# A change to a kernel

A Trainium2 kernel in raw Bass. Each change is traced through the code before it is run; then its result is given, and at the end why.

## The inputs

From the reference program:

~~~python
D_MODEL = 1024
BATCH = 1
SEQ = 512
DEPTH = 1
MIX_A = D_MODEL // 2
MIX_B = D_MODEL - MIX_A
CHUNK = 128
A_GROUPS = 4
A_GROUP_DIM = MIX_A // A_GROUPS
B_HEAD_DIM = 64
B_HEADS = MIX_B // B_HEAD_DIM
LORA_W = 64
LORA_A = 64
LORA_G = 160
RWKV_COLS = 3 * MIX_B + LORA_W + LORA_A + LORA_G
IN_COLS = 2 * MIX_A + RWKV_COLS
FFN_HIDDEN = ((8 * D_MODEL + 3 * 256 - 1) // (3 * 256)) * 256
ALPHA = (2 * DEPTH) ** 0.25
BETA = (8 * DEPTH) ** -0.25
LN_EPS = 1e-5
GN_EPS = 64e-5
D_MIX = D_MODEL
D_NSA = D_MIX // 2
D_CONV = D_MIX - D_NSA
HEAD_DIM = 64
N_HEADS = D_NSA // HEAD_DIM
N_KV = 2
REP = N_HEADS // N_KV
KV_W = N_KV * HEAD_DIM
N_GATES = 3 * N_HEADS
D_IN = D_NSA + 6 * KV_W + N_GATES + 3 * D_CONV
L_CMP = 32
S_CMP = 16
L_SLC = 64
N_SEL = 16
WINDOW = 512
Q_BLOCK = 128
CMP_HIDDEN = 256
CONV_W = 3
D_FF = 2816
N_BUCKETS = 32
MAX_DIST = 128
RMS_EPS = 1e-6
NEG = -1e30
FORCE_BONUS = 1e4
_drawn_inputs = setup_inputs
def setup_inputs(seed=0):
    out = dict(first_inputs(seed))
    for name, value in second_inputs(seed + 1).items():
        if name != "x":
            out[name + "_2"] = value
    return out
def setup_inputs(seed=0):
    import zlib
    import numpy as np
    out = dict(_drawn_inputs(seed))
    spreads = {}
    factors = {'b_ada': 2.867,
     'sg_ln_g': 8.0,
     'sg_ln_b': 38.459,
     'b_s': 4.264,
     'w_up': 7.739,
     'a0': 8.0,
     'k_k': 36.487,
     'k_a': 8.0,
     'lnx_g': 8.0,
     'lnx_b': 40.588,
     'pe_cmp_k_2': 3.769}
    for name, (base, spread) in spreads.items():
        noise = np.random.default_rng([zlib.crc32(name.encode()), seed]).standard_normal(out[name].shape)
        drawn = base * np.exp(spread * noise) if base else spread * noise
        out[name] = jnp.asarray(drawn.astype(out[name].dtype))
    for name, factor in factors.items():
        out[name] = (out[name] * factor).astype(out[name].dtype)
    return out
~~~

## The kernel

This version passes the check below. Parts that the changes do not touch are left out, as marked.

~~~python
import math
import numpy as np
import concourse.bass as bass
from concourse import mybir
F32 = mybir.dt.float32
F32R = mybir.dt.float32r
ACT = mybir.ActivationFunctionType
ALU = mybir.AluOpType
AX_X = mybir.AxisListType.X
P = 128
SEQ = 512
TT = SEQ // P
DM = 1024
KC = DM // P
MIX = 512
PAIRS = MIX // P
HD = 64
# ... lines 18 to 24 left out
N_HEADS, N_KV, REP = 8, 2, 4
L_CMP, S_CMP = 32, 16
N_CMP = (SEQ - L_CMP) // S_CMP + 1
CMP_HID = 256
CMP_W = 32
# ... lines 30 to 44 left out
def shape_constants():
    c = np.zeros((P, N_CONST), np.float32)
    p, f = np.arange(P)[:, None], np.arange(P)[None, :]
    def put(name, v):
        at, n = CONSTS[name]
# ... lines 50 to 55 left out
    half = (j // 16) == (i // 16)
    put("mask_s", np.concatenate([j <= i, (j < i) & half, j <= i, j < i], 1))
    put("mask_de", np.concatenate([(j > i) & half, (j > i) & ~half], 1))
# ... lines 59 to 69 left out
def weight_units():
# ... lines 71 to 73 left out
    win = [("lora0", ((lora, 256),)), ("lora1", ((lora + 160, 128),))]
    win += [(f"k{j}", ((base + MIX + 256 * j, 256),)) for j in range(2)]
    win += [(f"r{j}", ((base + 256 * j, 256),)) for j in range(2)]
    win += [(f"v{j}", ((base + 2 * MIX + 256 * j, 256),)) for j in range(2)]
    win += [(f"pv{j}", ((MIX + 256 * j, 256),)) for j in range(2)]
    win += [(f"pu{j}", ((256 * j, 256),)) for j in range(2)]
    ada = [(f"ada1_{k}", "w_ada", k * P, 1, ((3 * DM, 2 * DM),)) for k in range(KC)]
    ada += [(f"ada2_{k}", "w_ada", k * P, 1, ((2 * DM, DM), (5 * DM, DM))) for k in range(KC)]
    units += [(name, "w_in", 0, KC, ranges) for name, ranges in win] + ada
    units += [(f"out1_{n}", "w_out", 2 * n * P, 2, ((0, DM),)) for n in range(4)]
    for m in range(FT):
        units.append((f"up1_{m}", "w_ffn_in", 0, KC, ((m * P, P), (FFN + m * P, P))))
    for n in range(FT // 2):
        units.append((f"down1_{n}", "w_ffn_out", 2 * n * P, 2, ((0, DM),)))
    kv = MIX
    win2 = [("cmp", ((kv, 256),))]
    win2 += [(f"q{j}", tuple((HD * h, HD) for h in (2 * j, 2 * j + REP, 2 * j + 1, 2 * j + 1 + REP))) for j in range(2)]
    win2 += [("slc", ((kv + 256, 256),)), ("win", ((kv + 512, 256),)), ("gates", ((kv + 768, 24),))]
    for part, name in ((1, "cg"), (2, "xt"), (0, "bg")):
        win2 += [(f"{name}{j}", ((kv + 792 + part * MIX + 256 * j, 256),)) for j in range(2)]
    units += [(name, "w_in_2", 0, KC, ranges) for name, ranges in win2]
    units += [(f"out2_{n}", "w_out_2", 2 * ((n + 2) % 4) * P, 2, ((0, DM),)) for n in range(4)]
    units += [(f"up2_{m}", "w_ffn_up_2", 0, KC, ((m * P, P), (FFN + m * P, P))) for m in range(FT)]
    units += [(f"down2_{n}", "w_ffn_down_2", 2 * n * P, 2, ((0, DM),)) for n in range(FT // 2)]
    return units
UNITS = weight_units()
UNIT_AT = {u[0]: n for n, u in enumerate(UNITS)}
UNIT_SIZE = [u[3] * sum(w for _, w in u[4]) for u in UNITS]
# ... lines 102 to 107 left out
class Order:
    def __init__(self, eng, own):
        self.eng, self.own, self.count, self.last = eng, own, {}, None
    def done(self, ins, sem=None):
        sem = self.own if sem is None else sem
        self.count[sem.name] = self.count.get(sem.name, 0) + 1
        ins.then_inc(sem, 1)
        self.last = (sem, self.count[sem.name])
    def settle(self):
        self.eng.wait_ge(*self.last)
    def step(self, ins, sem=None):
        self.done(ins, sem)
        self.settle()
class Banks:
    def __init__(self):
        self.fills = [0] * 8
        self.drains = {"dve": [0] * 8, "act": [0] * 8}
        self.of = {}
        self.turn = 0
        self.shared = range(4, 8)
    def add(self, name, bank=None, dve=0, act=0, unit=None):
        if bank is None:
            bank = self.shared[self.turn % len(self.shared)]
            self.turn += 1
        before = {e: self.drains[e][bank] for e in self.drains}
        if unit is None:
            self.fills[bank] += 1
        self.drains["dve"][bank] += dve
        self.drains["act"][bank] += act
        after = {e: self.drains[e][bank] for e in self.drains}
        self.of[name] = (bank, self.fills[bank] if unit is None else SPLIT_AT[UNIT_AT[unit]] + 1, before, after,
                         unit is not None)
def plan_banks():
    b = Banks()
    turn = [0]
    def dense(name, drains):
        pair = 2 * (turn[0] % 2)
        turn[0] += 1
        for j, drain in enumerate(drains):
            b.add((name, j), pair + j, unit=name if j == len(drains) - 1 else None, **drain)
# ... lines 148 to 155 left out
    for name in ("lora0", "lora1", "k0", "k1", "r0", "r1", "v0", "v1"):
        dense(name, drains=[dict(dve=1, act=1)] * (1 if name == "lora1" else 2))
        if name == "lora0":
            b.add("bias", act=1)
        for step in EARLY.get(name, ()):
            plan_prep(b, *step)
    for name in ("pv0", "pv1", "pu0", "pu1"):
        dense(name, drains=[dict(act=1)] * 2)
        for step in EARLY.get(name, ()):
            plan_prep(b, *step)
    b.shared = range(8)
    for kind, *args in CHUNK_SCHEDULE:
        if kind == "stage":
            stage, p = args
            for name, drains in STAGE_BANKS[stage]:
                b.add((name[0], p, *name[1:]), **drains)
# ... lines 172 to 192 left out
    for m in range(FT):
        dense(f"up1_{m}", drains=[dict(act=1), dict(dve=1)])
    dense_rows("ff1", f"down1_{FT // 2 - 1}")
    plan_second(b, dense, dense_rows)
    return b.of
def plan_prep(b, p, part):
    for name, at, drain in (("z", 0, dict(act=1)), ("a", 0, dict(act=1)), ("kk", 6, dict(dve=1)),
                            ("bonus", 13, dict(dve=1)), ("g", 13, dict(act=1))):
# ... lines 201 to 207 left out
STAGE_BANKS = {
    "ta": ((("ta",), dict(act=1)), (("tv",), dict(act=1))),
    "s": tuple((("s", h), dict(dve=1)) for h in range(2)),
    "n": tuple((("n", h), dict(dve=1)) for h in range(2)),
    "mv": ((("mv",), dict(act=1)),),
    "q2": ((("q2",), dict(act=1)),),
    "q4": ((("q4",), dict(dve=2)), (("d4",), dict(act=1))),
    "r2": ((("r2",), dict(dve=1)), (("d8",), dict(act=1))),
    "tb": ((("tb",), dict(act=1)), (("tk",), dict(act=1))),
    "r3": ((("r3",), dict(dve=1)),),
    "fz": ((("f",), dict(act=1)), (("z1", 0), dict(act=1)), (("z1", 1), dict(dve=1))),
    "z2": tuple((("z2", i), dict(dve=1)) for i in range(2)),
    "g1": tuple((("g1", c), dict(dve=2)) for c in range(NCH)),
    "g2": tuple((("g2", c), dict(dve=1)) for c in range(NCH)),
    "yl": ((("yl",), dict(act=1)),)}
STAGE_ORDER = (("ta", 0), ("ta", 1), ("s", 0), ("n", 0), ("s", 1), ("n", 1), ("mv", 0), ("q2", 0), ("mv", 1), ("q2", 1),
               ("q4", 0), ("q4", 1), ("r2", 0), ("tb", 0), ("r2", 1), ("tb", 1), ("r3", 0), ("r3", 1), ("fz", 0),
               ("fz", 1), ("z2", 0), ("z2", 1), ("g1", 0), ("g1", 1), ("g2", 0), ("g2", 1), ("yl", 0), ("yl", 1))
BESIDE = {
    0: {("ta", 0): [("prep", 2, 0)], ("ta", 1): [("prep", 2, 1)], ("s", 0): [("prep", 2, 5)], ("n", 0): [("prep", 2, 2)],
        ("n", 1): [("prep", 2, 6), ("prep", 2, 7)], ("mv", 0): [("prep", 2, 4)], ("q2", 0): [("prep", 2, 8), ("sgu", 0)],
        ("mv", 1): [("prep", 2, 9)], ("q2", 1): [("prep", 2, 10), ("sgu", 1)], ("q4", 0): [("prep", 2, 11), ("sgu", 2)],
# ... lines 230 to 234 left out
    1: {("n", 1): [("ada", 6)], ("mv", 0): [("prep", 2, 13)], ("q2", 0): [("ada", 7)], ("q2", 1): [("ada", 8)],
# ... lines 236 to 260 left out
    for n, step in enumerate(chain):
# ... lines 262 to 267 left out
    for part in range(7):
        order += [("norm", 2, part), ("norm", 3, part)]
        if part in (1, 2, 3, 4, 5):
            order += begun[:1]
            begun = begun[1:]
    return order + begun + [("norm", 2, 7), ("mixer", 2), ("norm", 3, 7), ("mixer", 3)]
CHUNK_SCHEDULE = chunk_schedule()
ITEMS = [item for h in range(N_HEADS) for i in range(TT)
         for item in ([("cmp", None, i)] if h == 0 else []) + [("slc", h, i), ("win", h, i)]]
CMP_AT = [ITEMS.index(("cmp", None, i)) for i in range(TT)]
N_SLOTS = len(ITEMS) + 3
# ... lines 279 to 284 stand in the diff
    return [(st, slot - lag) for st, lag in (("scores", 0), ("turn2", 2), ("values", 3))
            if 0 <= slot - lag < len(ITEMS)]
def n_keys(item):
    br, _, i = ITEMS[item]
    return (P // S_CMP) * i + P // S_CMP - 1 if br == "cmp" else P * (i + 1)
def plan_second(b, dense, dense_rows):
# ... lines 291 to 303 stand in the diff
        dense(name, drains=[dict(act=1) if name[:2] == "cg" else dict(dve=1)] * 2)
        for slot in slots_of(n):
            for st, item in stages_of(slot):
                by_act = st == "turn2" or (st == "values" and ITEMS[item][0] == "cmp")
                b.add((st, item), **(dict(act=1) if by_act else dict(dve=1)))
    for k in range(PAIRS):
        b.add(("turn_o", k), act=1, dve=1)
    dense_rows("mix2", "out2_3", act=1)
    for k in range(KC):
        b.add(("h4", k), k, dve=1, act=1)
    for m in range(FT):
        dense(f"up2_{m}", drains=[dict(act=1, dve=1)] * 2)
    dense_rows("ff2", f"down2_{FT // 2 - 1}", act=1)
def build(nc, src, out):
# ... lines 318 to 321 left out
    def place(name, shape, dt=F32, at=None):
        size = (4 * int(np.prod(shape[1:])) + 31) // 32 * 32
        if at is None:
            at = byte["at"]
            byte["at"] += size
        t = nc.alloc_sbuf_tensor_at(name, list(shape), dt, offset=at)
        return t, at + size
# ... lines 329 to 335 left out
    act_hi, _ = place("act_hi", [P, KC, SEQ], F32R)
    act_lo, _ = place("act_lo", [P, KC, SEQ], F32R)
    xres, _ = place("xres", [P, TT, DM])
    acc, _ = place("acc", [P, 2 * DM])
    pc, _ = place("params", [P, N_COLS])
    omu, _ = place("one_minus_mu", [P, N_MU])
    oka, _ = place("one_minus_ka", [P, 4])
    affine, _ = place("affine", [P, 4, KC])
    modc, _ = place("mod_columns", [P, 2 * KC])
    ident, _ = place("ident", [P, P])
    bd64, _ = place("bd64", [P, P])
    stats, _ = place("stats", [P, 2, 6])
    mv, _ = place("mean_var", [P, TT, 2])
    rstd, _ = place("rstd", [P, TT])
    ones, _ = place("ones", [P, 1])
    bias4, _ = place("bias4", [4, SEQ])
    byte["small"] = byte["at"]
    byte["at"] += 64
    arena = byte["at"]
    nxt = arena
    def here(name, shape, dt=F32):
        nonlocal nxt
        t, nxt = place(name, shape, dt, nxt)
        return t
    kT, rT, vT = (here(f"{n}T", [P, PAIRS, SEQ]) for n in "krv")
# ... lines 361 to 371 left out
    pend = [here(f"chunk_decay{i}", [P, SEQ // CH]) for i in range(PAIRS)]
# ... lines 373 to 387 left out
    h_temp, _ = place("h_temp", [P, 2, SEQ], F32, pair_at + 12288)
    rps = [operands[q]["ar"][:, 0, :] for q in range(2)]
    squares_y, turned_y = ([operands[q][n] for q in range(2)] for n in ("kt", "bt"))
    row_a, _ = place("row_a", [P, DM], F32, pair_at)
    row_b, _ = place("row_b", [P, DM], F32, pair_at + 4096)
    up, z = place("up", [P, P], F32, pair_at + 8192)
    grow, z = place("grow", [N_HEADS, GRID], F32, z)
    assert z <= pair_at + 12288 <= pair_end
    onehot, z = place("onehot", [P, SEQ], F32, pair_at + 16384)
    relb, _ = place("relb", [P, N_HEADS], F32, z)
# ... lines 398 to 417 left out
                d["z1"], _ = place(f"z1_{q}", [P, TT, 2, P], F32, nxt)
            d[name] = here(f"{name}_{q}", shape)
        sets.append(d)
    assert nxt <= slots_at + 2 * 8192
    hid_hi, e1 = place("hid_hi", [P, FT, SEQ], F32R, arena)
    hid_lo, e1 = place("hid_lo", [P, FT, SEQ], F32R, e1)
    assert e1 <= nc.sbuf_usable_end, (e1, nc.sbuf_usable_end)
# ... lines 425 to 434 stand in the diff
    bgT = here("bgT", [P, 4, SEQ])
    cgT = here("cgT", [P, 4, SEQ])
    strip = here("strip", [P, N_HEADS, SEQ])
    o = here("o", [P, TT, MIX])
    blk = here("blk", [P, L_CMP // 2, 2 * N_CMP])
# ... lines 440 to 446 stand in the diff
    den8 = here("den8", [P, N_HEADS])
    weights8 = here("weights8", [P, N_HEADS])
    low = here("low", [P, 3])
    den = here("den", [P, 3])
    weights4 = here("weights4", [P, 4])
    sc4 = here("sc4", [P, SEQ])
    assert nxt <= nc.sbuf_usable_end, nxt
    scores = [acc[:, SEQ * j:SEQ * j + SEQ] for j in range(3)]
    probsT = [acc[:, 3 * SEQ:4 * SEQ], sc4[:]]
    before_turn = {n: acc[:, SEQ * j:SEQ * j + SEQ] for j, n in enumerate(("slc", "win", "gates"))}
    row3, z = place("row3", [P, DM], F32, arena + 4 * TT * DM)
    rms_t, z = place("rms_t", [P, DM], F32, z)
    rms_t3, _ = place("rms_t3", [P, DM], F32, z)
    row4, z = place("row4", [P, DM], F32, act_at)
    rms_t2, z = place("rms_t2", [P, DM], F32, z)
    rms_t4, _ = place("rms_t4", [P, DM], F32, z)
    squares, z = place("squares", [P, 2 * TT], F32, byte["small"])
    x_sums, _ = place("x_sums", [P, TT], F32, z)
    scratch = nc.dram_tensor("bias_rows", (N_HEADS, P, GRID), F32, kind="Internal").ap()
# ... lines 466 to 474 left out
    S = {n: sem(n) for n in ("silu_c", "future_ready", "ada_used_pe", "ada_scaled", "xn_ready", "affine1", "h_hi", "h_lo", "shift_ready", "lora_ready",
# ... lines 476 to 480 left out
                             "zeroed", "cmp_scaled", "exp_done", "gate_ready", "o_ready", "upper_free", "y2_hi", "y2_lo", "squares_ready",
                             "rms_ready", "rms_root", "x_rms_ready", "x_rms_root", "x_inverse", "conv1_ready", "gelu2", "prod2", "hid2_hi", "hid2_lo", "out_ready", "keys_part", "weight_ready")}
    def job(name):
        return bank_of[name]
    def bank(name):
        return banks[job(name)[0]]
    def claim(pe, name):
        b, _, before, _, _ = job(name)
# ... lines 489 to 492 left out
        b, n, _, _, by_unit = job(name)
# ... lines 494 to 496 left out
    def await_drained(eng, name, by):
        b, _, _, after, _ = job(name)
        eng.wait_ge(drained[by][b], after[by])
    def drained_at(name, by):
        b, _, _, after, _ = job(name)
        return drained[by][b], after[by]
    def drain(name, by):
        return drained[by][job(name)[0]]
# ... lines 505 to 510 left out
    def tok(t):
        return slice(t * P, (t + 1) * P)
    def chunk_of(c):
        return slice(c * CH, (c + 1) * CH)
    def head_of(h):
        return slice(h * HD, (h + 1) * HD)
    def piece(t, c):
        return slice(t * P + c * CH, t * P + (c + 1) * CH)
    def const(name):
        at, n = CONSTS[name]
# ... lines 521 to 524 left out
    mixed, _ = place("mixed", [P, DM], F32, arena)
    def second_act(act, a, convert, affine_hi, square_x, root_x, scaled_x):
        act.wait_ge(load["strip0"], 16)
        act.dma_start(strip[:], bass.AP(scratch.tensor, P - 1, [[GRID - 1, P], [P * GRID, N_HEADS], [1, SEQ]])).then_inc(load["strip"], 16)
# ... lines 529 to 532 left out
        def turned(name, values):
            await_full(act, ("turn_v", name))
            a.done(act.activation(values[:].rearrange("p t d -> p (t d)"), bank(("turn_v", name))[:], ACT.Copy),
                   drain(("turn_v", name), "act"))
        def compress(kv):
            j = "kv".index(kv)
            await_full(act, ("hidden", kv))
            a.done(act.activation(hc[:].rearrange("p a b -> p (a b)"), bank(("hidden", kv))[:, 0:4 * N_CMP], ACT.Gelu_apprx_tanh),
                   drain(("hidden", kv), "act"))
            if kv == "k":
                act.dma_start(w1[:], src["w1"][1]).then_inc(load["w1"], 16)
            await_full(act, ("compressed", kv))
# ... lines 545 to 554 stand in the diff
                    a.done(act.activation(vc4[rows, n, :], b[rows, HD * n:HD * n + HD], ACT.Copy),
                           drain(("compressed", kv), "act"))
        for name in FIRST_UNITS:
            if name != FIRST_UNITS[0]:
                convert()
            b0 = bank((name, 0))
            if name in ("cmp", "q0", "q1"):
# ... lines 562 to 578 stand in the diff
                await_full(act, (name, 0))
                a.done(act.activation(before_turn[name][0:24], b0[0:24, :], ACT.Sigmoid), drain((name, 0), "act"))
            if name == "win":
                turned("slc", vsl)
            if name in ("q1", "win"):
                compress("k" if name == "q1" else "v")
        turned("win", vwn)
        await_full(act, ("turn_v", "gates"))
        a.done(act.activation(gate[:].rearrange("p t g -> p (t g)"), bank(("turn_v", "gates"))[:, 0:24 * TT], ACT.Copy),
               drain(("turn_v", "gates"), "act"))
        for n, name in enumerate(SLOT_UNITS):
            convert()
            for slot in slots_of(n):
                if 0 <= slot - 2 < len(ITEMS):
                    item = slot - 2
                    w = n_keys(item) if ITEMS[item][0] != "cmp" else N_HEADS * CMP_W
                    await_full(act, ("turn2", item))
# ... lines 596 to 598 left out
                    a.done(act.activation(probsT[item % 2][:, 0:w], b[:, 0:w], ACT.Copy), drain(("turn2", item), "act"))
                if 0 <= slot < len(ITEMS):
                    x, w = slot % 3, n_keys(slot)
                    act.wait_ge(S["low_ready"], slot + 1)
                    if ITEMS[slot][0] == "cmp":
                        a.step(act.activation(p8[:, :, 0:w], p8[:, :, 0:w], ACT.Exp), S["exp_done"])
                    else:
                        a.step(act.activation(scores[x][:, 0:w], scores[x][:, 0:w], ACT.Exp, bias=low[:, x:x + 1],
                                              scale=-1.0, accum_out=den[:, x:x + 1]), S["exp_done"])
                if 0 <= slot - 3 < len(ITEMS) and ITEMS[slot - 3][0] == "cmp":
                    i = ITEMS[slot - 3][2]
                    await_full(act, ("values", slot - 3))
                    a.done(act.activation(o[:, i, :].rearrange("p (g j d) -> p j g d", g=N_KV, d=HD),
                                          bank(("values", slot - 3))[:].rearrange("p (j g d) -> p j g d", g=N_KV, d=HD), ACT.Copy),
                           drain(("values", slot - 3), "act"))
            if name[:2] == "cg":
                for j in range(2):
                    await_full(act, (name, j))
                    a.done(act.activation(cgT[:, 2 * int(name[2]) + j, :], bank((name, j))[:], ACT.Copy), drain((name, j), "act"))
        act.wait_ge(S["upper_free"], 1)
        for k in range(4):
            await_drained(act, (f"bg{k // 2}", k % 2), "dve")
            a.done(act.activation(act_hi[:, 4 + k, :], bgT[:, k, :], ACT.Copy), S["y2_hi"])
        for k in range(PAIRS):
            await_full(act, ("turn_o", k))
            a.done(act.activation(act_hi[:, k, :], bank(("turn_o", k))[:], ACT.Copy), drain(("turn_o", k), "act"))
# ... lines 625 to 647 left out
        for m in range(FT):
# ... lines 649 to 652 left out
            for j in range(2):
                await_full(act, (name, j))
                a.done(act.activation(pair[j], bank((name, j))[:], ACT.Copy, scale=col("cffn", 2 * 2 * FT + FT * j + m)),
# ... lines 656 to 659 left out
            a.done(act.activation(hid_hi[:, m, :], pair[1], ACT.Copy), S["hid2_hi"])
# ... lines 661 to 667 left out
    def second_dve(dve, d, ts, tt, stt, affine_lo, x_mean_square, inverse_x):
        V = dve
        temp4 = acc[:].rearrange("p (a n) -> p a n", a=4)
        affine_lo("h3", "nmp", temp4)
        def windows(kv):
            j = "kv".index(kv)
            pe_at = COLS["pe_" + kv]
            if j:
                await_full(dve, ("hidden", "k"))
            for g in range(N_KV):
                rows = slice(HD * g, HD * g + HD)
                x = kvc[rows, j, :].rearrange("p (m l o) -> p o l m", l=8, o=2)
                for odd in range(2):
                    for half in range(2):
                        pe_c = pc[rows, pe_at + 16 * half + odd:pe_at + 16 * half + 16:2]
# ... lines 683 to 696 stand in the diff
        def lo_of_convolution(k):
            dve.wait_ge(S["y2_hi"], k + 1)
            tt(act_lo[:, 4 + k, :], bgT[:, k, :], act_hi[:, 4 + k, :].bitcast(F32), ALU.subtract, sem=S["y2_lo"])
        def convolve(k, tap):
            if tap == 0:
                ts(bgT[:, k, :], cgT[:, k, :], col("cmix", 8 + k))
            else:
                stt(bgT[:, k, tap:], cgT[:, k, 0:SEQ - tap], col("cmix", 8 - 4 * tap + k), bgT[:, k, tap:], ALU.mult, ALU.add)
        def by_group(x):
            return x.rearrange("p (j g) n -> p j g n", g=N_KV)
        def cmp_scores(slot, i):
# ... lines 708 to 711 left out
            b = bank(("scores", slot))[:, 0:N_HEADS * CMP_W].rearrange("p (h n) -> p h n", n=CMP_W)
            tt(by_group(p8[:, :, 0:w]), by_group(b[:, :, 0:w]),
               strip[:].rearrange("p (g j) s -> p j g s", g=N_KV)[:, :, :, at + L_CMP - 1:SEQ:S_CMP], ALU.add,
               sem=drain(("scores", slot), "dve"))
            d.step(V.tensor_reduce(out=low8[:], in_=p8[:, :, 0:w], op=ALU.min, axis=AX_X))
            tt(p8[:, :, 0:w], low8[:].unsqueeze(2).to_broadcast([P, N_HEADS, w]), p8[:, :, 0:w], ALU.subtract,
               sem=S["low_ready"])
        def cmp_weights(i):
            w = n_keys(CMP_AT[i])
            d.step(V.tensor_reduce(out=den8[:], in_=p8[:, :, 0:w], op=ALU.add, axis=AX_X))
            d.step(V.reciprocal(weights8[:], den8[:]))
            tt(weights8[:].rearrange("p (j g) -> p j g", g=N_KV), weights8[:].rearrange("p (j g) -> p j g", g=N_KV),
               gate[:, i, :].rearrange("p (g j k) -> p j g k", g=N_KV, k=3)[:, :, :, 0], ALU.mult)
            tt(p8[:, :, 0:w], p8[:, :, 0:w], weights8[:].unsqueeze(2).to_broadcast([P, N_HEADS, w]), ALU.mult,
               sem=S["cmp_scaled"])
        def head_scores(slot, h, i):
# ... lines 728 to 731 left out
            d.step(V.tensor_tensor_reduce(out=scores[x][:, 0:w], in0=bank(("scores", slot))[:, 0:w],
                                          in1=strip[:, h, at:at + w], scale=1.0, scalar=3e38, op0=ALU.add, op1=ALU.min,
                                          accum_out=low[:, x:x + 1]), drain(("scores", slot), "dve"))
            d.step(V.tensor_copy(low[:, x:x + 1], low[:, x:x + 1]), S["low_ready"])
        for n, name in enumerate(SLOT_UNITS):
            for slot in slots_of(n):
# ... lines 738 to 740 left out
                if 0 <= slot < len(ITEMS):
                    br, h, i = ITEMS[slot]
                    if br == "cmp":
# ... lines 744 to 746 left out
                if 0 <= slot - 3 < len(ITEMS) and ITEMS[slot - 3][0] != "cmp":
                    item = slot - 3
                    br, h, i = ITEMS[item]
# ... lines 750 to 755 left out
                if 0 <= slot - 1 < len(ITEMS):
                    item = slot - 1
                    br, h, i = ITEMS[item]
                    dve.wait_ge(S["exp_done"], item + 1)
                    if br == "cmp":
                        cmp_weights(i)
                        continue
                    part = ("cmp", "slc", "win").index(br)
# ... lines 764 to 781 left out
        for k in range(PAIRS):
            await_full(dve, ("turn_o", k))
            await_drained(dve, ("turn_o", k), "act")
            tt(act_lo[:, k, :], bank(("turn_o", k))[:], act_hi[:, k, :].bitcast(F32), ALU.subtract, sem=drain(("turn_o", k), "dve"))
# ... lines 786 to 790 left out
        def add_rms(stage, e, t, row, temp, sem):
            dve.wait_ge(S["rms_root"], TT * e + t + 1)
            d.step(V.reciprocal(rstd[:, t:t + 1], rstd[:, t:t + 1]))
            for j in range(2):
                h = slice(SEQ * j, SEQ * j + SEQ)
# ... lines 796 to 809 left out
        for m in range(FT):
# ... lines 811 to 822 left out
            tt(hid_lo[:, m, :], pair[1], hid_hi[:, m, :].bitcast(F32), ALU.subtract, sem=S["hid2_lo"])
# ... lines 824 to 829 left out
    def second_pe(pe, three, next_unit, dense_feature, dense_token, dense_rows, turn_x, fill):
        turn_x("h3", (S["xn3_first"], 0), xn2, tiles=TILE_ORDER[0])
        def compress(kv):
            j = "kv".index(kv)
            pe.wait_ge(load["w1"], 16 * (j + 1))
            pe.wait_ge(load["tabs"], 32)
            pe.wait_ge(S["blk_ready"], 8 * (j + 1))
            claim(pe, ("hidden", kv))
            b = bank(("hidden", kv))
            for half in range(2):
                for l in range(L_CMP // 2):
                    mm = pe.matmul(b[:, 2 * N_CMP * half:2 * N_CMP * half + 2 * N_CMP], w1[:, l, P * half:P * half + P],
                                   blk[:, l, :], start=l == 0, stop=l == L_CMP // 2 - 1)
            fill(("hidden", kv), mm)
            claim(pe, ("compressed", kv))
            await_drained(pe, ("hidden", kv), "act")
            b = bank(("compressed", kv))
            for n in range(1 if kv == "k" else 2 * N_KV):
                for half in range(2):
                    if kv == "k":
                        mm = pe.matmul(b[:, 0:2 * N_CMP], w2k[:, half, :], hc[:, half, :], start=half == 0, stop=half == 1)
                    else:
                        g = n % N_KV
                        mm = pe.matmul(b[CMP_W * n:CMP_W * n + N_CMP, HD * n:HD * n + HD],
                                       hc[:, half, N_CMP * g:N_CMP * g + N_CMP], w2v[:, half, :], start=half == 0, stop=half == 1)
            fill(("compressed", kv), mm)
        def gates_features():
            (hi, lo), w = next_unit("gates")
            claim(pe, ("gates", 0))
            for k in range(KC):
                mm = three(bank(("gates", 0))[0:24, :], (hi[:, k, :], lo[:, k, :]), (act_hi[:, k, :], act_lo[:, k, :]),
                           k == 0, k == KC - 1)
            mm.then_inc(full_sem(("gates", 0))[0], 1)
        def turn_v(name):
            last = 1 if name != "gates" else 0
            await_drained(pe, (name, last), "act")
            claim(pe, ("turn_v", name))
            n = 24 if name == "gates" else P
            for t in range(TT):
                mm = pe.transpose(bank(("turn_v", name))[:, n * t:n * t + n], before_turn[name][0:n, tok(t)], ident[0:n, 0:n])
            fill(("turn_v", name), mm)
        for name in FIRST_UNITS:
            if name in ("slc", "win"):
                dense_feature(name, 2)
            elif name == "gates":
                gates_features()
            else:
                dense_feature(name, 2, stage="h3" if name == FIRST_UNITS[0] else None)
            if name == "win":
                turn_v("slc")
            if name in ("q1", "win"):
                compress("k" if name == "q1" else "v")
        turn_v("win")
        turn_v("gates")
        def attention(slot):
            for st, item in stages_of(slot):
                br, h, i = ITEMS[item]
                w = n_keys(item)
                b = bank((st, item))
# ... lines 889 to 899 stand in the diff
                        mm = pe.transpose(b[:, tok(m)], p8[:].rearrange("p h n -> p (h n)")[:, tok(m)], ident[:])
                elif st == "turn2":
                    pe.wait_ge(S["exp_done"], item + 1)
                    for j in range(i + 1):
                        mm = pe.transpose(b[:, tok(j)], scores[item % 3][:, tok(j)], ident[:])
                elif br == "cmp":
                    await_drained(pe, ("turn2", item), "act")
                    for m in range(2):
                        mm = pe.matmul(b[:, 256 * m:256 * m + 256], probsT[item % 2][:, tok(m)],
                                       vc4[:].rearrange("p n d -> p (n d)"), start=True, stop=True)
                else:
                    await_drained(pe, ("turn2", item), "act")
                    for j in range(i + 1):
                        mm = pe.matmul(b[:, 0:HD], probsT[item % 2][:, tok(j)],
# ... lines 914 to 920 stand in the diff
            slots = list(slots_of(n))
            steps = 2 * KC
            dense_feature(name, 2, lambda k: [attention(s) for s in slots[k * len(slots) // steps:(k + 1) * len(slots) // steps]],
                          upper_first=name == "bg1")
        for k in range(PAIRS):
            claim(pe, ("turn_o", k))
            await_drained(pe, ("values", len(ITEMS) - 1), "dve")
            for t in range(TT):
                mm = pe.transpose(bank(("turn_o", k))[:, tok(t)], o[:, t, P * k:P * k + P], ident[:])
# ... lines 930 to 941 left out
    def finish(sp):
        for t in range(TT):
            sp.wait_ge(S["out_ready"], t + 1)
            sp.dma_start(out[0, tok(t), :], xres[:, t, :]).then_inc(load["out"], 16)
# ... lines 946 to 949 left out
        at, n = CONSTS["ident"]
# ... lines 951 to 1002 left out
    def _(pool):
        o = Order(pool, pool_step)
        def split(units):
            for n in units:
                i, size = SPLIT_AT[n], UNIT_SIZE[n]
                pool.wait_ge(hi_ready, i + 1)
                pool.tensor_tensor(wlo[i % SPLIT][:, :size], raw[n % RAW][:, :size], whi[i % SPLIT][:, :size],
                                   ALU.subtract).then_inc(lo_ready, 1)
# ... lines 1011 to 1023 left out
        for kind, *args in CHUNK_SCHEDULE:
# ... lines 1025 to 1038 left out
            elif kind == "mixer" and args[0] < 2:
                part, at, n = ((uT, 0, 4), (vT, 4, 2))[args[0]]
                pool.wait_ge(S["y_hi"], args[0] + 1)
                o.step(pool.tensor_tensor(act_lo[:, at:at + n, :], part[:, 0:n, :], act_hi[:, at:at + n, :].bitcast(F32),
                                          ALU.subtract), S["y_lo"])
                if args[0] == 0:
                    split(SPLIT_UNITS[len(W_IN1):len(W_IN1) + 2])
        split(SPLIT_UNITS[len(W_IN1) + 2:SPLIT_AT[UNIT_AT["cmp"]]])
        second = SPLIT_AT[UNIT_AT["cmp"]]
# ... lines 1048 to 1054 left out
    def _(act):
        a = Order(act, act_step)
        at = [0]
        def convert():
# ... lines 1059 to 1066 left out
            a.done(act.activation(whi[i % SPLIT][:, :UNIT_SIZE[n]], raw[n % RAW][:, :UNIT_SIZE[n]], ACT.Copy),
# ... lines 1068 to 1072 left out
        def normalise(n, t, sem):
            act.wait_ge(S["offset_ready"], TT * n + t + 1)
            a.done(act.activation(xres[:, t, :], xres[:, t, :], ACT.Identity, bias=mv[:, t, 0:1], scale=rstd[:, t:t + 1]), sem)
        for t in range(TT):
            normalise(0, t, S["xn_ready"])
        def affine_hi(stage, part):
            if isinstance(part, str):
                for k in range(KC):
                    await_full(act, (stage, k))
                    a.done(act.activation(act_hi[:, k, :], bank((stage, k))[:], ACT.Copy, scale=col(part, k)),
# ... lines 1083 to 1085 left out
            for k in range(KC):
                await_full(act, (stage, k))
                a.done(act.activation(act_hi[:, k, :], bank((stage, k))[:], ACT.Identity,
                                      bias=affine[:, part + 1, k:k + 1], scale=affine[:, part, k:k + 1]),
# ... lines 1090 to 1108 left out
        def unshifted(name, j, dest, mu):
            await_full(act, (name, j))
            a.done(act.activation(dest, bank((name, j))[:], ACT.Copy, scale=omu[:, mu:mu + 1]), drain((name, j), "act"))
        def prep_act(p, part):
# ... lines 1113 to 1123 left out
            elif part == 5:
# ... lines 1125 to 1127 left out
                a.done(act.activation(kk, kT[:, p, :], ACT.Copy, scale=col("k_k", p)), S["kk_raw"])
            elif part == 2:
                act.wait_ge(S["cs_ready"], p + 1)
                a.done(act.activation(kt, cs, ACT.Exp, scale=-DECAY), S["exp_ready"])
                a.done(act.activation(a_, a_, ACT.Exp, scale=-DECAY), S["exp_ready"])
                a.step(act.activation(cs, cs, ACT.Exp, scale=DECAY), S["exp_ready"])
                a.done(act.activation(a_, a_, ACT.Copy, scale=-1.0), S["minus_ready"])
            elif part == 4:
                act.wait_ge(S["r_ready"], p + 1)
                a.done(act.activation(kt, bt, ACT.Identity, bias=oka[:, p:p + 1], scale=col("k_a", p)), S["ep_ready"])
                a.done(act.activation(rT[:, p, :], rT[:, p, :], ACT.Copy, scale=col("r_k", p)), S["ep_ready"])
# ... lines 1139 to 1141 left out
            elif part == 13:
                await_full(act, ("g", p))
                a.done(act.activation(kT[:, p, :], bank(("g", p))[:], ACT.Copy), drain(("g", p), "act"))
        def bias_rows():
            await_full(act, "bias")
            a.step(act.activation(grow[:, 0:SEQ], bank("bias")[0:N_HEADS, :], ACT.Copy, scale=-1.0), drain("bias", "act"))
            act.wait_ge(S["future_ready"], 1)
            act.dma_start(scratch, grow[:].unsqueeze(1).to_broadcast([N_HEADS, P, GRID])).then_inc(load["strip0"], 16)
        for name in W_IN1:
# ... lines 1151 to 1179 left out
            else:
                half = slice(256 * int(name[2]), 256 * int(name[2]) + 256)
                for j in range(2):
                    await_full(act, (name, j))
                    a.done(act.activation(pv[:, 2 * j:2 * j + 2, half], bank((name, j))[:].rearrange("p (t d) -> p t d", t=2),
# ... lines 1185 to 1187 left out
        def chunk_act(stage, p):
            d = sets[p % 2]
            def copy(o, name, i):
                a.done(act.activation(o, i, ACT.Copy), drain(name, "act"))
# ... lines 1192 to 1204 left out
            elif stage == "q2":
                copy(d["dur"][:, :, 0:2 * CH], ("q2", p), blocks(source(("q2", p))[:], 2 * CH))
# ... lines 1207 to 1215 left out
        def norm_act(p, part):
# ... lines 1217 to 1223 left out
            elif part == 6:
                await_full(act, ("yt", p))
                a.done(act.activation(turned_y[q][:], bank(("yt", p))[:], ACT.Identity, bias=col("lnx_b", p),
                                      scale=col("lnx_g", p)), drain(("yt", p), "act"))
        def mixer_act(n):
            if n == 0:
                act.wait_ge(S["u_ready"], 4)
                await_drained(act, ("g1", PAIRS - 1, NCH - 1), "dve")
                a.done(act.activation(act_hi[:, 0:4, :], uT[:], ACT.Copy), S["y_hi"])
                convert()
                convert()
            elif n == 1:
                act.wait_ge(S["yb_ready"], 2)
                a.done(act.activation(act_hi[:, 4:6, :], vT[:, 0:2, :], ACT.Copy), S["y_hi"])
            else:
                act.wait_ge(S["yb_ready"], n + 1)
                a.done(act.activation(act_hi[:, 4 + n, :], vT[:, n, :], ACT.Copy), S["y_hi"])
        def ada_act(i):
            n = UNIT_AT[ada_unit(i)]
            raw_ready(act, n)
            a.done(act.activation(raw[n % RAW][:], raw[n % RAW][:], ACT.Copy, scale=col("c", (i - 1) % KC)), S["ada_scaled"])
# ... lines 1245 to 1321 left out
    def _(dve):
        d = Order(dve, dve_step)
        V = dve
# ... lines 1325 to 1357 left out
        def affine_lo(stage, part, temp):
            for k in range(KC):
# ... lines 1360 to 1362 left out
                if isinstance(part, str):
                    stt(act_lo[:, k, :], bank((stage, k))[:], col(part, k), act_hi[:, k, :].bitcast(F32), ALU.mult,
                        ALU.subtract, sem=drain((stage, k), "dve"))
# ... lines 1366 to 1368 left out
                tt(act_lo[:, k, :], full, act_hi[:, k, :].bitcast(F32), ALU.subtract, sem=S["h_lo"])
        def mod_columns(sums, part, g, b, sh, sc, sem=None):
# ... lines 1371 to 1399 left out
        def prep_dve(p, part):
            a_, cs, sq = operands[p]["ar"][:, 1, :], work["cs"][:], work["sq"][:]
            if part == 1:
# ... lines 1403 to 1406 left out
                tt(a_, cs, a_, ALU.subtract, sem=S["cs_ready"])
# ... lines 1408 to 1461 left out
        def add(name, o, x, y):
            d.done(V.tensor_tensor(o, x, y, ALU.add), drain(name, "dve"))
        def chunk_dve(stage, p):
# ... lines 1465 to 1493 left out
            elif stage == "z2":
                for i in range(2):
                    x = source(("z2", p, i))[:]
                    await_drained(dve, ("z1", p, i), ("act", "dve")[i])
                    half = slice(2 * i, 2 * i + 2)
# ... lines 1499 to 1542 left out
        for kind, *args in CHUNK_SCHEDULE:
# ... lines 1544 to 1553 left out
            elif kind == "cols1":
                q, rows = args[0], operands[0]["ar"][:, 1, :].rearrange("p (a n) -> p a n", a=4)
# ... lines 1556 to 1561 left out
            elif kind == "mixer" and args[0] >= 2:
                n = args[0]
                dve.wait_ge(S["y_hi"], n + 1)
                tt(act_lo[:, 4 + n, :], vT[:, n, :], act_hi[:, 4 + n, :].bitcast(F32), ALU.subtract, sem=S["y_lo_last"])
# ... lines 1566 to 1593 left out
        for m in range(FT):
# ... lines 1595 to 1599 left out
            tt(hid_lo[:, m, :], acc[:, SEQ:2 * SEQ], hid_hi[:, m, :].bitcast(F32), ALU.subtract, sem=S["hid_ready"])
# ... lines 1601 to 1623 left out
    def _(pe):
# ... lines 1625 to 1779 left out
        def chunk_pe(stage, p):
# ... lines 1781 to 1788 left out
            def diagonal(o, l, r):
                for b in range(2 * TT):
                    for c in range(NCH):
                        x, rows = r(b, chunk_of(c)), chunk_of(c)
# ... lines 1793 to 1820 left out
            elif stage == "mv":
# ... lines 1822 to 1824 left out
                for t in range(TT):
                    for h in range(2):
                        for c in range(NCH):
                            rows, at = chunk_of(c), P * t + HD * h
                            mm = product(out[0][rows, at:at + HD], s["blk"][rows, h, t, HD + 3 * CH:HD + 4 * CH], s["vt"][rows, t, head_of(h)])
                last = [mm]
            elif stage == "q2":
                for h in range(2):
                    await_drained(pe, ("n", p, h), "dve")
                for h, t in BLOCKS:
                    for w, (l, r) in enumerate(((of_blk(HD + CH), low(0)), (low(0), of_blk(HD + CH)))):
                        for c in range(NCH):
                            b, rows = TT * h + t, chunk_of(c)
                            mm = product(out[0][rows, 2 * CH * b + CH * w:2 * CH * b + CH * w + CH], l(b, rows), r(b, rows))
                last = [mm]
            elif stage == "q4":
                await_drained(pe, ("q2", p), "act")
# ... lines 1842 to 1856 left out
            elif stage == "fz":
# ... lines 1858 to 1860 left out
                for t in range(TT):
                    for h in range(2):
                        for c in range(NCH):
                            rows, at = chunk_of(c), 2 * P * (t % 2) + P * h
# ... lines 1865 to 1868 left out
            elif stage == "z2":
                await_drained(pe, ("f", p), "act")
                for t in range(TT):
                    if t % 2 == 0:
                        await_drained(pe, ("z1", p, t // 2), ("act", "dve")[t // 2])
                    for h in range(2):
                        for c in range(NCH):
                            rows, at = chunk_of(c), 2 * P * (t % 2) + P * h
# ... lines 1877 to 1896 left out
            elif stage == "yl":
                for t in range(TT):
                    for h in range(2):
                        at = P * t + HD * h
                        for k, r, first in ((HD, lambda rows: s["z0"][rows, t, h, HD:P], True),
                                            (HD + 2 * CH, lambda rows: s["vt"][rows, t, head_of(h)], False)):
                            for c in range(NCH):
                                rows = chunk_of(c)
# ... lines 1905 to 2006 left out
    for _, matrix, row, tiles, ranges in UNITS:
# ... lines 2008 to 2034 left out
~~~

## The check

Each version is built for the chip and then run in the instruction-level simulator with its race detector on. The run must end, and the outputs must be finite and agree with the reference within bounds. A version can fail by a data race, a semaphore race, a deadlock, NaN or inf, wrong values, a read of memory that it has not written, or a refusal by the build. The simulator fills memory that was never written with NaN and refuses most reads of bytes that still belong to an earlier tile.

## Change 1, to the kernel above

~~~diff
--- before.py
+++ after.py
@@ -279,6 +279,9 @@
 SLOT_UNITS = ("cg0", "cg1", "xt0", "xt1", "bg0", "bg1")
 PER_UNIT = -(-N_SLOTS // len(SLOT_UNITS))
 FIRST_UNITS = ("cmp", "q0", "q1", "slc", "win", "gates")
+KEY_DRAINS = dict(act=2 * N_KV, dve=2 * N_KV)
+FIRST_DRAINS = {"cmp": [dict(act=1)] * 2, "q0": [dict(act=2, dve=2)] * 2, "q1": [dict(act=2, dve=2)] * 2,
+                "slc": [KEY_DRAINS, dict(act=1)], "win": [KEY_DRAINS, dict(act=1)], "gates": [dict(act=1)]}
 def slots_of(n):
     return range(PER_UNIT * n, min(PER_UNIT * (n + 1), N_SLOTS))
 def stages_of(slot):
@@ -291,13 +294,13 @@
     for k in range(KC):
         b.add(("h3", k), k, dve=1, act=1)
     for name in FIRST_UNITS:
-        dense(name, drains=[dict(act=1)] * (1 if name == "gates" else 2))
+        dense(name, drains=FIRST_DRAINS[name])
         if name in ("q1", "win"):
             kv = "k" if name == "q1" else "v"
             if name == "win":
                 b.add(("turn_v", "slc"), act=1)
             b.add(("hidden", kv), act=1)
-            b.add(("compressed", kv), act=N_KV if kv == "k" else 2 * N_KV)
+            b.add(("compressed", kv), **(dict(act=1, dve=1) if kv == "k" else dict(act=2 * N_KV)))
     for name in ("win", "gates"):
         b.add(("turn_v", name), act=1)
     for n, name in enumerate(SLOT_UNITS):
@@ -425,10 +428,9 @@
     nxt = arena
     xn2, _ = place("xn2", [P, TT, DM], F32, nxt)
     w1 = here("w1", [P, L_CMP // 2, CMP_HID])
-    qT = here("qT", [P, PAIRS, SEQ])
+    q2, _ = place("q2", [P, N_HEADS, SEQ], F32R, arena)
     kvc = here("kvc", [P, 2, SEQ])
-    ksl = here("ksl", [P, 2, SEQ])
-    kwn = here("kwn", [P, 2, SEQ])
+    ksl, kwn = ([here(f"{n}_{part}", [P, N_KV, SEQ], F32R) for part in ("hi", "lo")] for n in ("ksl", "kwn"))
     vsl = here("vsl", [P, TT, P])
     vwn = here("vwn", [P, TT, P])
     gate = here("gate", [P, TT, 24])
@@ -440,7 +442,7 @@
     w2k = here("w2k", [P, 2, P])
     w2v = here("w2v", [P, 2, HD])
     hc = here("hc", [P, 2, 2 * N_CMP])
-    kc2 = here("kc2", [P, N_KV, CMP_W])
+    kc2 = [here(f"kc2_{part}", [P, N_KV, CMP_W], F32R) for part in ("hi", "lo")]
     vc4 = here("vc4", [P, 2 * N_KV, HD])
     p8 = here("p8", [P, N_HEADS, CMP_W])
     low8 = here("low8", [P, N_HEADS])
@@ -545,10 +547,8 @@
             b = bank(("compressed", kv))
             act.wait_ge(S["zeroed"], 1)
             if kv == "k":
-                for g in range(N_KV):
-                    rows = slice(HD * g, HD * g + HD)
-                    a.done(act.activation(kc2[rows, g, 0:N_CMP], b[rows, N_CMP * g:N_CMP * g + N_CMP], ACT.Copy),
-                           drain(("compressed", kv), "act"))
+                a.done(act.activation(kc2[0][:, :, 0:N_CMP], b[:, 0:N_KV * N_CMP].rearrange("p (g n) -> p g n", g=N_KV), ACT.Copy),
+                       drain(("compressed", kv), "act"))
             else:
                 for n in range(2 * N_KV):
                     rows = slice(CMP_W * n, CMP_W * n + N_CMP)
@@ -562,17 +562,18 @@
                 for j in range(2):
                     await_full(act, (name, j))
                     if name == "cmp":
-                        ins = act.activation(kvc[:, j, :], bank((name, j))[:], ACT.Copy)
-                    else:
-                        ins = act.activation(qT[:, 2 * int(name[1]) + j, :], bank((name, j))[:], ACT.Copy, scale=-(HD ** -0.5))
-                    a.done(ins, drain((name, j), "act"))
+                        a.done(act.activation(kvc[:, j, :], bank((name, j))[:], ACT.Copy), drain((name, j), "act"))
+                        continue
+                    for g in range(N_KV):
+                        rows = head_of(g)
+                        a.done(act.activation(q2[rows, 2 * int(name[1]) + j + REP * g, :], bank((name, j))[rows, :], ACT.Copy,
+                                              scale=-(HD ** -0.5)), drain((name, j), "act"))
             elif name in ("slc", "win"):
                 keys = ksl if name == "slc" else kwn
                 await_full(act, (name, 0))
                 for g in range(N_KV):
-                    rows = slice(HD * g, HD * g + HD)
-                    a.done(act.activation(keys[rows, g, :], b0[rows, :], ACT.Copy),
-                           drain((name, 0), "act") if g else S["keys_part"])
+                    for half in (g, 1 - g):
+                        a.done(act.activation(keys[0][head_of(half), g, :], b0[head_of(g), :], ACT.Copy), drain((name, 0), "act"))
                 await_full(act, (name, 1))
                 a.done(act.activation(before_turn[name], bank((name, 1))[:], ACT.Copy), drain((name, 1), "act"))
             else:
@@ -683,14 +684,34 @@
                         tt(blk[HD * odd:HD * odd + HD, 8 * half:8 * half + 8, N_CMP * g:N_CMP * g + N_CMP],
                            x[:, odd, :, half:half + N_CMP], pe_c.unsqueeze(2).to_broadcast([HD, 8, N_CMP]), ALU.add,
                            sem=S["blk_ready"])
-        for keys in (ksl, kwn):
+        def low_queries(name):
+            for j in range(2):
+                await_drained(dve, (name, j), "act")
+                for g in range(N_KV):
+                    h = 2 * int(name[1]) + j + REP * g
+                    d.done(V.scalar_tensor_tensor(out=q2[head_of(1 - g), h, :], in0=bank((name, j))[head_of(g), :],
+                                                  scalar=-(HD ** -0.5), in1=q2[head_of(g), h, :].bitcast(F32),
+                                                  op0=ALU.mult, op1=ALU.subtract), drain((name, j), "dve"))
+        def low_keys(name, keys):
+            await_drained(dve, (name, 0), "act")
             for g in range(N_KV):
-                d.step(V.memset(keys[HD * (1 - g):HD * (1 - g) + HD, g, :], 0.0))
-        for zeros in (kc2, vc4, p8):
-            d.step(V.memset(zeros[:], 0.0), S["zeroed"] if zeros is p8 else None)
+                for half in (g, 1 - g):
+                    d.done(V.tensor_tensor(keys[1][head_of(half), g, :], bank((name, 0))[head_of(g), :],
+                                           keys[0][head_of(g), g, :].bitcast(F32), ALU.subtract), drain((name, 0), "dve"))
+        for zeros in (vc4, p8):
+            d.step(V.memset(zeros[:], 0.0))
+        for part in range(2):
+            d.step(V.tensor_copy(kc2[part][:], p8[:, 0:N_KV, :]), S["zeroed"] if part else None)
         await_drained(dve, ("cmp", 1), "act")
         windows("k")
+        low_queries("q0")
+        low_queries("q1")
         windows("v")
+        await_drained(dve, ("compressed", "k"), "act")
+        d.done(V.tensor_tensor(kc2[1][:, :, 0:N_CMP], bank(("compressed", "k"))[:, 0:N_KV * N_CMP].rearrange("p (g n) -> p g n", g=N_KV),
+                               kc2[0][:, :, 0:N_CMP].bitcast(F32), ALU.subtract), drain(("compressed", "k"), "dve"))
+        low_keys("slc", ksl)
+        low_keys("win", kwn)
         dve.wait_ge(load["strip"], 16)
         await_drained(dve, ("turn_v", "gates"), "act")
         ts(gate[:, 0, 0:3 * N_HEADS:3], gate[:, 0, 0:3 * N_HEADS:3], col("has_key"))
@@ -889,11 +910,15 @@
                 claim(pe, (st, item))
                 if st == "scores" and br == "cmp":
                     for j in range(REP):
-                        mm = pe.matmul(b[:, 2 * CMP_W * j:2 * CMP_W * j + 2 * CMP_W].rearrange("p (g n) -> p g n", g=N_KV)[:, :, 0:w],
-                                       qT[:, j, tok(i)], kc2[:, :, 0:w], start=True, stop=True)
+                        for g in range(N_KV):
+                            at, even = CMP_W * (N_KV * j + g), w + w % 2
+                            for part in range(2):
+                                mm = pe.matmul(b[:, at:at + even], q2[:, j + REP * g, tok(i)], kc2[part][:, g, 0:even],
+                                               start=part == 0, stop=part == 1)
                 elif st == "scores":
-                    mm = pe.matmul(b[:, 0:w], qT[:, h % REP, tok(i)], (ksl if br == "slc" else kwn)[:, h // REP, 0:w],
-                                   start=True, stop=True)
+                    for part in range(2):
+                        mm = pe.matmul(b[:, 0:w], q2[:, h, tok(i)], (ksl if br == "slc" else kwn)[part][:, h // REP, 0:w],
+                                       start=part == 0, stop=part == 1)
                 elif st == "turn2" and br == "cmp":
                     pe.wait_ge(S["cmp_scaled"], i + 1)
                     for m in range(2):
@@ -914,7 +939,7 @@
                                        (vsl if br == "slc" else vwn)[:, j, HD * (h // REP):HD * (h // REP) + HD],
                                        start=j == 0, stop=j == i)
                 fill((st, item), mm)
-        await_drained(pe, ("win", 0), "act")
+        await_drained(pe, ("win", 0), "dve")
         for name in ("win", "gates"):
             await_drained(pe, ("turn_v", name), "act")
         for n, name in enumerate(SLOT_UNITS):
~~~

### Trace

1. The hunks, in order.
   - Plan constants: `KEY_DRAINS`, `FIRST_DRAINS` give new drain counts for the banks of `q0`, `q1`, `slc`, `win`.
   - `plan_second`: uses those counts; `("compressed","k")` becomes one act and one dve drain.
   - Placement: `qT` goes; `q2` [P,8,512] F32R is placed at `arena`; `ksl`, `kwn`, `kc2` become hi/lo F32R pairs.
   - ScalarE `compress`: one copy to `kc2[0]`.
   - ScalarE first units: `q2` half-partition writes, four `keys[0]` writes per key unit; `S["keys_part"]` is no longer incremented here.
   - VectorE: `low_queries`, `low_keys`, the low part of `kc2`, and zeroing through `p8`.
   - TensorE `scores`: two accumulating matmuls per product, on `q2` and hi/lo keys.
   - TensorE: the `win` wait changes from act to dve.

2. Drain counts. For `q0`, bank j gets two act increments (g = 0, 1) and two dve increments from `low_queries`; the plan says `dict(act=2, dve=2)`. For `slc` bank 0, g in 2 by half in 2 gives four on each engine, equal to `KEY_DRAINS`. `compressed k` gives one and one. `gates` and the second `slc`/`win` banks keep one act. The counts agree.

3. Space. `qT` was 4*512*4 = 8192 bytes and is removed. `ksl` and `kwn` together go from 2*4096 to 4*4096, which is +8192. `kc2` goes from 256 to 512 bytes. The sequence from `nxt` grows by 256 bytes. The total depends on left-out lines, and the growth is small, so no sum is formed. `q2` costs nothing in that sequence, which raises the question of whose bytes it uses.

4. Where is `q2`? The lines stand together: `nxt = arena`, `xn2, _ = place("xn2", [P, TT, DM], F32, nxt)`, `w1 = here("w1", [P, L_CMP // 2, CMP_HID])`. The end returned for `xn2` is discarded, so `nxt` is still `arena` when `here` places `w1`. Thus `w1` occupies arena+0 to arena+16*256*4 = arena+16384. `q2, _ = place("q2", [P, N_HEADS, SEQ], F32R, arena)` occupies arena+0 to arena+8*512*4 = arena+16384. The two tensors cover exactly the same bytes, as does `xn2` (4*1024*4 = 16384).

5. Is `w1` dead before `q2` is written? The PE order is `cmp`, `q0`, `q1`, `compress("k")`, `slc`, `win`, with `compress("v")` after `win`. `compress("k")` reads `w1[:, l, ...]` for l = 0..15 and both halves, so it reads all 16384 bytes per partition. ScalarE writes `q2` when `q0` and `q1` drain. For `q0`, j = 0, g = 0, the write is h = 0, rows 0 to 63; g = 1 gives h = 4, rows 64 to 127. For `q1`, j = 1, g = 1, it is h = 3+4 = 7. VectorE then fills the other rows of each h. After `q1` every byte of `w1` has a query writer, while `w1` is needed for k just then and for v later. It is not dead.

6. Does any wait order these accesses? PE waits in `compress("k")` ahead of its reads of `w1` are `load["w1"]` at 16, `load["tabs"]` at 32, `S["blk_ready"]` at 8, and the claim of the `hidden` bank. `blk_ready` reaches 8 in `windows("k")`, which VectorE runs before `low_queries("q0")`. So that wait is not behind the VectorE writes into `q2`. In `low_queries` the only waits are `await_drained(dve, (name, j), "act")`: they follow ScalarE's query copy and know nothing of the PE reads or of `load["w1"]`. The claim covers a bank's earlier users. Its printed part takes the bank's drains `before`, and could at most put one bank's query drains ahead of the hidden matmuls. If it did that for the queries, the matmuls would read queries in place of weights.

7. The second load gives a check that does not depend on the bank. After the k activation ScalarE issues `act.dma_start(w1[:], src["w1"][1])`, a write of all 16384 bytes. It follows `await_full(act, ("hidden", "k"))`, that is, the k matmuls. VectorE reaches `low_queries("q1")` on its own queue once ScalarE has drained `q1`, and ScalarE has no wait for those VectorE drains in the printed lines before the DMA. `windows("v")` waits for `hidden k` only after `low_queries`. So the DMA write and the eight VectorE writes of `q2` have no order in the printed waits. The Trainium skill's big-picture page says engines run in parallel and synchronise only through semaphores, and that unsynchronised access to the same memory is a hazard.

8. If the schedule happened to order everything, would the result hold? The DMA puts v weights over the queries after `compress("k")`. No printed line rewrites `q2` before the `scores` matmuls read `q2[:, h, tok(i)]`. The scores would be products of weights read as queries. The first `w1` load, whose issuer is in left-out lines, must also have landed before the k matmuls; query writes before it are lost, and those after it spoil the weights. No order of these accesses is right.

9. Remaining places. In `low_queries` the input rows are `head_of(g)` in PSUM and SBUF alike, so there is one PSUM tensor input, and the output is on the other half. The product needs q hi in half g and q lo in half 1-g, with the same key in both halves: `keys[part]` is written in both, so hi and lo both contract with the full key. That arithmetic is right. The `kc2` copy takes all 128 rows of `compressed k`, matching `w2k`'s P columns.

10. Compressed widths: w = 7, 15, 23, 31 gives `even` = 8, 16, 24, 32. `kc2` has CMP_W = 32 columns, with column 31 zeroed by the `tensor_copy` from `p8`, whose memset is a settled step. Nothing out of bounds. ScalarE waits on `S["zeroed"]`, incremented at the last copy, before writing `kc2[0]`. The low write of `kc2[1]` follows on the same VectorE queue after settled steps. This closes.

11. Key readiness: PE's `await_drained(pe, ("win", 0), "dve")` follows `low_keys("win")`. VectorE runs `low_keys("slc")` and all of `low_queries` earlier, and each of those instructions increments a drain. Whether a drain on one bank is proof of the completion of another's could be asked, but the claims on reused banks and the later slots lie in partly left-out lines. It is not the deciding matter.

12. Deadlock. VectorE waits for `hidden k` full in `windows("v")`; that needs `blk_ready` 8 and `w1`, both given earlier. `slc` reuses the `q0` pair, whose dve drains come before `windows("v")`. `low_keys` comes after `compressed k`, which ScalarE drains without needing the keys' low parts. No cycle shows in the printed lines.

13. Weighing. The certain fault is `q2` on top of a live `w1`. With the race detector on, the unordered VectorE writes against the PE reads and against the second `w1` DMA are met first; wrong scores would follow otherwise. The forecast is a data race, with wrong values as the lesser alternative.

Verdict before the run: it fails with a data race (chance of passing: 3 in 100).

### Result

The version failed with a data race.

~~~text
RaceCondition: Single-core race (core 0)
WRITE(q2_151) without proper synchronization with prior op WRITE(w1_150) that updates load_w1 to 16, but this WRITE only waited on load_w1 >= 0. The prior op is SDMA packets on HWDGE queue of Activation (qActDynamicHW) engines 0,1,2,3,4,5,6,7,8,9,10,11,12,13,14,15 (#24 on engine 0).
Prior Instruction I-1470 : ACT DMACopy out=[dt.float32@w1_150_set:[[4096, 128], [1, 4096]]] in=[dt.float32@in_w1_set:[[4096, 128], [1, 4096]]] queue=qActDynamicHW mode=Copy oob_is_err=True cce_op=AluOpType.bypass single_packet=False ant_dge_precooked=True  update:S[load_w1]+=16
Current Instruction I-1479 : ACT Activation wait:S[filled2]>=45 out=[dt.float32r@q2_151_set:[[4096, 64], [1, 512]]] in=[dt.float32@bank2_set:[[512, 64], [1, 512]], 0, -0.125, 0] func=ActivationFunctionType.Copy  update:S[act_drained2]++1
~~~

## Trying a fix

Steps 4 to 6 found this overlap. The message shows its first meeting: `q2_151`, written by ScalarE's 64-row, -0.125 copy, overlies `w1_150`, whose 16-count load by I-1470 it never awaited. `w1` needs other bytes; `bgT` and `cgT`, idle until the slots, span exactly 16384.

~~~diff
--- before.py
+++ after.py
@@ -428,6 +428,5 @@
     nxt = arena
     xn2, _ = place("xn2", [P, TT, DM], F32, nxt)
-    w1 = here("w1", [P, L_CMP // 2, CMP_HID])
-    q2, _ = place("q2", [P, N_HEADS, SEQ], F32R, arena)
+    q2 = here("q2", [P, N_HEADS, SEQ], F32R)
     kvc = here("kvc", [P, 2, SEQ])
     ksl, kwn = ([here(f"{n}_{part}", [P, N_KV, SEQ], F32R) for part in ("hi", "lo")] for n in ("ksl", "kwn"))
@@ -435,4 +434,5 @@
     vwn = here("vwn", [P, TT, P])
     gate = here("gate", [P, TT, 24])
+    w1, _ = place("w1", [P, L_CMP // 2, CMP_HID], F32, nxt)
     bgT = here("bgT", [P, 4, SEQ])
     cgT = here("cgT", [P, 4, SEQ])
~~~

`q2` then overlies only `xn2`, read before the query units. `w1` ends exactly where `cgT` ends, and TensorE finishes `compress("v")` before `cg0` fills, so `cgT` and `bgT` are written later. The total stays unchanged. The risk is a left-out user of those bytes when the first `w1` load is issued, or a second fault in the low parts that the race hid. A pass is the likelier outcome. Chance of passing: 83 in 100.

The patched version passed the check.

The run confirms that moving `w1` ends the race and shows none in the low parts; the patched version was not run on a chip. It cures the fault, keeps the whole change and its order of units, and adds no bytes. "`q2` then overlies only `xn2`" is false: `kT`, `hid_hi` and `mixed` also start at `arena`. That the bytes of `bgT` and `cgT` were free at the first load rested on left-out lines.

## Why change 1 failed

When a tensor placed by offset takes over the bytes of another, each of its first writes on those bytes must be ordered, directly or through another engine, after every load, write and read of the other on them, save those that are ordered after its own last use of them. The DMA page of the Trainium skill gives the rule for a load: only the full semaphore increment shows that it has landed. Before the change, `qT = here(...)` lay after `w1`, clear of its bytes.

A chip would be harmed: ScalarE's own later `act.dma_start(w1[:], src["w1"][1])` puts weights over the queries before `scores` reads them (not run).

The trace in hindsight. The forecast was right, and the overlap was found. Steps 4 and 5 decided it: the shared `arena` address, and `w1` still live when `q2` is written. Step 13 is false in "the unordered VectorE writes against the PE reads and against the second `w1` DMA are met first": the pair reported is ScalarE's query copy against the first load. Step 8 had touched that load, leaving its issuer to left-out lines; the message shows the Activation queue. Step 6 rested partly on unprinted lines of `claim`. The conflicts of steps 6 and 7 are absent from the patched version, where `w1` and `q2` share no bytes.

To carry over. When a new tensor is placed by offset over another, list every load, write, read and reload of the old one, and check that on shared bytes each first write of the new one, on whichever engine, is ordered, directly or through another engine, after all of them save those that are ordered after the new one's last use.
